# A change to a kernel

A Trainium2 kernel in Tile for eight cores. Each change is traced through the code before it is run; then its result is given, and at the end why.

## The inputs

From the reference program:

~~~python
D_MODEL = 1024
BATCH = 1
SEQ = 512
DEPTH = 1
GRID_W = 64
N_MEM = 256
EPS = 1e-6
ATT_HEADS = 8
ATT_KV_HEADS = 2
ATT_HEAD_DIM = 64
ATT_WIDTH = ATT_HEADS * ATT_HEAD_DIM
KV_WIDTH = ATT_KV_HEADS * ATT_HEAD_DIM
ROPE_THETA = 10000.0
Q_BLOCK = 128
SGU_GROUPS = 4
SGU_WIDTH = 512
SGU_GROUP_CH = SGU_WIDTH // SGU_GROUPS
SGU_CHUNK = 128
IN_COLS = ATT_WIDTH + 2 * KV_WIDTH + 2 * SGU_WIDTH + 2 * D_MODEL
X_HEADS = 4
X_HEAD_DIM = 128
X_WIDTH = X_HEADS * X_HEAD_DIM
N_GROUPS = 4
EXPERTS_PER_GROUP = 4
N_EXPERTS = N_GROUPS * EXPERTS_PER_GROUP
TOP_K = 2
D_EXPERT = 512
kernel_name = "hybrid_gated_gqa_gmlp_hmoe_encoder"
_drawn_inputs = setup_float32
def setup_float32(seed: int = 0) -> dict:
    key = jax.random.key(0)
    ks = iter(jax.random.split(key, 40))
    L = DEPTH
    f32 = jnp.float32
    def nrm(shape, scale):
        return jax.random.normal(next(ks), shape, f32) * scale
    def gain(shape):
        return 1.0 + 0.1 * jax.random.normal(next(ks), shape, f32)
    return {
        'x': nrm((BATCH, SEQ, D_MODEL), 1.0),
        'mem': nrm((BATCH, N_MEM, D_MODEL), 1.0),
        'g_mix': gain((L, D_MODEL)),
        'w_in': nrm((L, D_MODEL, IN_COLS), D_MODEL ** -0.5),
        'g_q': gain((L, ATT_HEAD_DIM)),
        'g_k': gain((L, ATT_HEAD_DIM)),
        'w_att_out': nrm((L, ATT_WIDTH, D_MODEL), ATT_WIDTH ** -0.5),
        'sgu_ln_g': gain((L, SGU_WIDTH)),
        'sgu_ln_b': nrm((L, SGU_WIDTH), 0.02),
        'w_s': nrm((L, SGU_GROUPS, SGU_CHUNK, SGU_CHUNK), 0.5 * SGU_CHUNK ** -0.5),
        'b_s': 1.0 + nrm((L, SGU_GROUPS, SGU_CHUNK), 0.1),
        'w_sgu_out': nrm((L, SGU_WIDTH, D_MODEL), SGU_WIDTH ** -0.5),
        'w_out': nrm((L, D_MODEL, D_MODEL), D_MODEL ** -0.5),
        'g_cross': gain((L, D_MODEL)),
        'g_mem': gain((L, D_MODEL)),
        'w_cq': nrm((L, D_MODEL, X_WIDTH), D_MODEL ** -0.5),
        'w_ckv': nrm((L, D_MODEL, 2 * X_WIDTH), D_MODEL ** -0.5),
        'w_co': nrm((L, X_WIDTH, D_MODEL), X_WIDTH ** -0.5),
        'g_moe': gain((L, D_MODEL)),
        'w_rg': nrm((L, D_MODEL, N_GROUPS), D_MODEL ** -0.5),
        'b_rg': nrm((L, N_GROUPS), 0.01),
        'w_re': nrm((L, D_MODEL, N_EXPERTS), D_MODEL ** -0.5),
        'b_re': nrm((L, N_EXPERTS), 0.01),
        'w_gate': nrm((L, N_EXPERTS, D_MODEL, D_EXPERT), D_MODEL ** -0.5),
        'w_up': nrm((L, N_EXPERTS, D_MODEL, D_EXPERT), D_MODEL ** -0.5),
        'w_down': nrm((L, N_EXPERTS, D_EXPERT, D_MODEL), D_EXPERT ** -0.5),
        'g_final': gain((D_MODEL,)),
    }
def setup_float32(seed=0):
    import zlib
    import numpy as np
    out = dict(_drawn_inputs(seed))
    spreads = {}
    factors = {'g_q': 7.466,
     'g_k': 7.169,
     'sgu_ln_b': 6.183,
     'g_cross': 4.043,
     'b_rg': 20.104,
     'b_re': 12.583}
    for name, (base, spread) in spreads.items():
        noise = np.random.default_rng([zlib.crc32(name.encode()), seed]).standard_normal(out[name].shape)
        drawn = base * np.exp(spread * noise) if base else spread * noise
        out[name] = __import__('jax').numpy.asarray(drawn.astype(out[name].dtype))
    for name, factor in factors.items():
        out[name] = (out[name] * factor).astype(out[name].dtype)
    return out
def setup_inputs():
    return {k: jnp.asarray(v).astype(jnp.bfloat16) for k, v in setup_float32(0).items()}
~~~

## The kernel

This version passes the check below. Parts that the changes do not touch are left out, as marked.

~~~python
import contextlib
import numpy as np
import concourse.bass as bass
from concourse import mybir
from concourse.libnrt import PhysicalAddress
from concourse.replica_groups import get_dma_mask_from_physical, logical_to_physical_core_id
AF = mybir.ActivationFunctionType
OP = mybir.AluOpType
AX = mybir.AxisListType
BF = mybir.dt.bfloat16
F32 = mybir.dt.float32
FR = mybir.dt.float32r
G8 = [list(range(8))]
C8 = ("core_a", "core_b", "hbm")
EPS = 1e-6
CAP = 128
LIM = CAP
def input_shard_spec():
    return {
        "mem": (None, C8, None),
        "w_ckv": (None, None, C8),
        "sgu_ln_g": (None, C8),
        "sgu_ln_b": (None, C8),
        "w_s": (None, ("core_a", "core_b"), None, None),
        "b_s": (None, ("core_a", "core_b"), None),
        "w_gate": (None, C8, None, None),
        "w_up": (None, C8, None, None),
        "w_down": (None, C8, None, None),
    }
def _rope_tables():
    pos = np.arange(512)
    row = (pos // 64).astype(np.float32)
    col = (pos % 64).astype(np.float32)
    inv = (10000.0 ** (-np.arange(16, dtype=np.float32) / 16)).astype(np.float32)
    ang = np.concatenate([row[:, None] * inv, col[:, None] * inv], axis=1)
    t = np.stack([np.cos(ang) * 8.0, np.sin(ang) * 8.0], axis=1).astype(np.float32)
    return np.ascontiguousarray(t.reshape(4, 128, 2, 32).transpose(1, 0, 2, 3))
def kernel(tc, ins, outs):
    nc = tc.nc
    V, A, P, T, SP = nc.vector, nc.scalar, nc.gpsimd, nc.tensor, nc.sync
    with contextlib.ExitStack() as es:
# ... lines 42 to 44 left out
        pr = es.enter_context(tc.psum_pool(name="pr", bufs=1))
        E_ = mybir.EngineType
        es.enter_context(tc.manual_schedule(engines={E_.PE, E_.Activation, E_.DVE, E_.SP}))
        sync_dep = mybir.DependencyInfo(mybir.DependencyClass.Sync, mybir.DependencyReason.DATA)
        flow = []
        def load(out, src, after=None, depth=4):
            d = SP.dma_start(out=out, in_=src)
            if len(flow) >= depth:
                tc.add_manual_dep(d.ins, flow[-depth].ins.name, sync_dep, reason="paced loads")
            if after is not None:
                tc.add_manual_dep(d.ins, after.ins.name, sync_dep, reason="exchange goes first")
            flow.append(d)
            return d
        nosync = mybir.DependencyInfo(mybir.DependencyClass.NoSync, mybir.DependencyReason.DATA)
        last_pool = []
        def po(inst):
            if last_pool:
                tc.add_manual_dep(inst.ins, last_pool[-1].ins.name, nosync, reason="GpSimd order")
            last_pool.append(inst)
            return inst
        def warm(n):
            for _ in range(n):
                mm(wbank[:], ident[:], wz[:], True, True)
        def S(name, shape, dt=BF, tag=None):
            return sb.tile(list(shape), dt, name=name, tag=tag or name)
        def D(name, shape, dt=F32, tag=None):
            return dbl.tile(list(shape), dt, name=name, tag=tag or name.rstrip("0123456789"))
        def PS(name, shape, dt=F32):
            return pp.tile(list(shape), dt, name=name, tag="ps")
        def coll(dst, src, st, **kw):
            with tc.collective(replica_groups=G8, shared_outs=[dst], sems=1, stream=st) as cc:
                (recv,) = cc.sems
                n = cc.remote_dma_broadcast_einops(dst, src, remote_sem=recv, **kw)
                po(cc.last_trigger)
                cc.wait_inc(recv, n, acquire=[dst])
        def mm(out, l, r, start, stop):
            T.matmul(out, l, r, start=start, stop=stop, skip_group_check=True)
        def rsq(ap, p, n):
            po(P.tensor_tensor(ap, ap, nhalf[0:p, 0:n], OP.pow))
        def ptr3(ap, n):
            return ap.unsqueeze(2).to_broadcast([128, ap.shape[1], n])
        wbank = pr.tile([128, 512], F32, name="wbank", tag="wbank")
        ident = S("ident", [128, 128])
# ... lines 88 to 90 left out
        A.dma_start(out=gm8[:], in_=ins["g_mix"][0].rearrange("(k p) -> k p", p=128))
# ... lines 92 to 98 left out
        A.dma_start(out=gqk[:, 0], in_=ins["g_q"][0:1, :].partition_broadcast(128))
        A.dma_start(out=gqk[:, 1], in_=ins["g_k"][0:1, :].partition_broadcast(128))
        A.dma_start(out=m32[:], in_=ins["mem"][0])
        pid = SP.partition_id()
# ... lines 103 to 110 left out
        SP.dma_start(out=rope[:], in_=rope_d[:])
        SP.dma_start(out=gme[:], in_=ins["g_mem"][0].rearrange("(p k) -> p k", p=128))
        wG = S("wG", [128, 8, 256])
        SP.dma_start(out=wG[:], in_=wv[:, :, bass.ds(pid * 256 + 1792, 256)])
# ... lines 115 to 123 left out
        TA = S("TA", [128, 4, 2, 64], F32)
        TB = S("TB", [128, 4, 2, 64], F32)
        wB = S("wB", [128, 8, 5, 64], FR)
        def conv(eng, n):
            return (eng.copy if eng is A else eng.tensor_copy)(wB[:, :, n], wA[:, n])
        def table(eng, a):
            for tab, gg, n in ((TA, gqk, 0), (TB, gsw, 1)):
                for t in range(2):
                    r = eng.tensor_tensor(tab[:, :, a].rearrange("p i (j t) -> p i j t", t=2)[:, :, :, t], rope[:, :, n],
                                          gg[:, a].rearrange("p (j t) -> p j t", t=2)[:, :, t].unsqueeze(1).to_broadcast([128, 4, 32]), OP.mult)
                    if eng is P:
                        po(r)
# ... lines 136 to 138 left out
        def mem_norm():
            jm = D("jm", [128, 1024], BF, tag="jk")
            A.activation(jm[0:32], m32[:], AF.Square, accum_out=mss[:])
            po(P.tensor_scalar(mss[:], mss[:], 1.0 / 1024, EPS, OP.mult, OP.add))
            rsq(mss[:], 32, 1)
            po(P.tensor_tensor(dgf[:], ident[0:32, 0:32], mss[:].to_broadcast([32, 32]), OP.mult))
            po(P.tensor_copy(dgm[:, 0], dgf[:]))
            po(P.tensor_tensor(dgm[:, 1], dgf[:], dgm[:, 0], OP.subtract))
        gv = S("gv", [32, 128])
        V.memset(gv[:], 0.0)
        def load_gain(n, src):
            SP.dma_start(out=gv[n * 8:n * 8 + 8, :], in_=src.rearrange("(k p) -> k p", p=128))
# ... lines 151 to 154 left out
        wckv = S("wckv", [128, 8, 128])
        wAS = S("wAS", [128, 8, 1024])
        def load_as(h, nm, p0):
            load(wAS[p0:p0 + 64, 2 * h:2 * h + 2], ins[nm][0, 128 * h:128 * h + 128].rearrange("(k p) c -> p k c", p=64))
        load_gain(0, ins["g_cross"][0])
        SP.dma_start(out=wsr[:], in_=ins["w_s"][0, 0])
# ... lines 161 to 165 left out
        SP.dma_start(out=lng[:], in_=ins["sgu_ln_g"][0:1, :].partition_broadcast(128))
        load_as(1, "w_att_out", 0)
        SP.dma_start(out=lnb[:], in_=ins["sgu_ln_b"][0:1, :].partition_broadcast(128))
        load_as(1, "w_sgu_out", 64)
        SP.dma_start(out=bsc[:], in_=ins["b_s"][0].rearrange("o p -> p o"))
# ... lines 171 to 175 left out
        SP.dma_start(out=xown[:], in_=x[bass.ds(pid * 64, 64), :])
        wOut = S("wOut", [128, 8, 1024])
        def load_out(h, after=None):
            load(wOut[:, h:h + 1], ins["w_out"][0, 128 * h:128 * h + 128].rearrange("(k p) c -> p k c", p=128), after=after)
# ... lines 180 to 195 left out
        def sumsq(eng, i):
            jk = D(f"jk{i}", [128, 1024], BF, tag="jk")
            if eng is A:
                A.activation(jk[:], xt[i][:], AF.Square, accum_out=ss[:, i:i + 1])
            else:
                V.scalar_tensor_tensor(jk[:], xt[i][:], 1.0, xt[i][:], OP.mult, OP.mult, accum_out=ss[:, i:i + 1])
# ... lines 202 to 223 left out
        mT = S("mT", [128, 8, 256])
# ... lines 225 to 228 left out
        e64 = S("e64", [128, 2, 4], F32)
        V.tensor_scalar(e64[:, 1], mx_[:], 64 * EPS, None, OP.mult)
        V.tensor_scalar(e64[:, 0], mx_[:], 4096 * EPS, None, OP.mult)
        rsm = S("rsm", [128, 4], F32)
        po(P.tensor_tensor(rsm[:], mx_[:], nhalf[:, 0:4], OP.pow))
        wH = S("wH", [128, 8, 256], FR)
        rsh = S("rsh", [128, 4], F32)
        po(P.tensor_scalar(rsh[:], rsm[:], 0.5, None, OP.mult))
        coll(mT[:], mto[:], "m", repeat="R p f -> S p R f")
        po(P.tensor_copy(wH[:, 0:4], wG[:, 0:4]))
        gsv = S("gsv", [128, 4, 64], F32)
        gu = S("gu", [128, 4, 64])
# ... lines 241 to 246 left out
        tq = pr.tile([128, 512], FR, name="tq", tag="res0")
        tk = pr.tile([128, 512], FR, name="tk", tag="res1")
        def normed(b):
            sl = slice(2 * b, 2 * b + 2)
            V.tensor_tensor(qk[:, sl, 1], qk[:, sl, 1], ptr3(ssq[:, 1, sl], 64), OP.mult)
        def turned(i, a):
            T.transpose((tk if a else tq)[0:64, i * 128:(i + 1) * 128], qk[:, i, a], idr[:])
        def half(b, a, cp):
            sl = slice(b * 256, b * 256 + 256)
            cp((kT if a else qT)[:, sl], (tk if a else tq)[0:64, sl])
        gth = [S(f"gth{b}", [128, 2, 256]) for b in range(2)]
        zg0 = wbank[:].rearrange("p (a c) -> p a c", c=256)
        def gate_mm(i, z, ks=range(8)):
            for k in ks:
                mm(z, xT[:, k, i * 128:(i + 1) * 128], wH[:, k], k == 0, k == 7)
        def gate_act(i, z):
            A.activation(gth[i // 2][:, i % 2], z, AF.Tanh, scale=rsh[:, i:i + 1])
        def sq_v(i):
            jv = D(f"jv{i}", [128, 64], tag="jv")
            V.scalar_tensor_tensor(jv[:], gsv[:, i], 1.0, gsv[:, i], OP.mult, OP.mult, accum_out=st[:, i, 1:2])
        def sq_a(i, a, z):
            jq = D(f"js{i}{a}", [128, 64], BF, tag="jq")
            A.activation(jq[:], z[:, a * 64:a * 64 + 64], AF.Square, accum_out=ssq[:, a, i:i + 1])
        def k_pow(lo_, hi_):
            V.tensor_tensor(ssq[:, 1, lo_:hi_], ssq[:, 1, lo_:hi_], e64[:, 1, lo_:hi_], OP.add)
            rsq(ssq[:, 1, lo_:hi_], 128, hi_ - lo_)
        def sgu_v(i):
            A.activation(gsv[:, i], zs[i][:, 128:192], AF.Gelu_apprx_tanh, scale=rsm[:, i:i + 1], accum_out=st[:, i, 0:1])
        def sgu_u(i):
            A.activation(gu[:, i], zs[i][:, 256:320], AF.Gelu_apprx_tanh, scale=rsm[:, i:i + 1])
            A.activation(vb[:, i], zs[i][:, 192:256], AF.Copy, scale=rsm[:, i:i + 1])
        zs = []
        for i in range(4):
            z = PS(f"zA{i}", [128, 320])
            zs.append(z)
            for k in range(8):
                mm(z[:], xT[:, k, i * 128:(i + 1) * 128], wB[:, k].rearrange("p n c -> p (n c)"), k == 0, k == 7)
            if i == 3:
# ... lines 285 to 294 left out
                k_pow(3, 4)
                po(P.tensor_copy(wH[:, 4:8], wG[:, 4:8]))
            t1 = D(f"t1{i}", [128, 2, 64], tag="t1")
            t2 = D(f"t2{i}", [128, 2, 64], tag="t2")
# ... lines 299 to 310 left out
            elif i == 2:
                sgu_v(i)
            else:
                sq_a(3, 0, z)
                sgu_v(3)
                sgu_u(2)
                sgu_u(3)
            V.tensor_tensor(qk[:, i], t1[:], t2[:], OP.add)
            if i in (1, 2):
                k_pow(0 if i == 1 else 2, i + 1)
            if 0 < i < 3:
                sq_v(i - 1)
        A.activation(dum[:], nhalf[:], AF.Exp)
        turned(2, 0)
        gps2 = PS("gps2", [128, 160], BF)
        turned(3, 0)
        T.transpose(gps2[:, 0:32], gv[:], ident[:32, :32])
        T.transpose(gps2[:, 32:160], wsr[:], ident[:])
        normed(1)
        turned(2, 1)
        turned(3, 1)
        gate_mm(0, zg0[:, 0], range(4, 8))
        V.scalar_tensor_tensor(ssq[:, 0], ssq[:, 0], 64.0, e64[:, 0], OP.mult, OP.add)
        sq_v(2)
        sq_v(3)
        half(1, 1, V.tensor_copy)
        half(1, 0, V.tensor_copy)
        stR = S("stR", [128, 8, 8], F32)
        coll(stR[:], st[:].rearrange("p i a -> p (i a)"), "st", repeat="R p f -> S p R f")
        rsq(ssq[:, 0], 128, 4)
        snd1 = S("snd1", [128, 8, 2, 64])
        snd2 = S("snd2", [128, 8, 64])
        PT = S("PT", [128, 4, 512])
        osg = S("osg", [128, 4, 64])
        oT = pr.tile([128, 512], F32, name="oT", tag="res0")
        ssx, pes = [], []
        for i in range(4):
            s = PS(f"s{i}", [128, 512])
            mm(s[:], qT[:, i * 128:(i + 1) * 128], kT[:], True, True)
            ssx.append(s)
        sms = S("sms", [128, 4], F32)
        zg1 = pr.tile([128, 2, 256], F32, name="zg1", tag="res1")
# ... lines 353 to 355 left out
        bsf = S("bsf", [128, 1], F32)
        def gcol(n):
            return gT[:, n * 8:(n + 1) * 8]
        def att_m(i, *between):
            nm = D(f"nm{i}", [128, 1], tag="nm")
            V.tensor_reduce(nm[:], ssx[i][:], AX.X, OP.max)
            for f in between:
                f()
            V.tensor_scalar(nm[:], nm[:], ssq[:, 0, i:i + 1], -1.0, OP.mult, OP.mult)
            pe = dbl.tile([128, 512], BF, name=f"pe{i}", tag="pe", bufs=4)
            A.activation(pe[:], ssx[i][:], AF.Exp, bias=nm[:], scale=ssq[:, 0, i:i + 1], accum_out=sms[:, i:i + 1])
            pes.append(pe)
        def att_d(i):
            tp = PS(f"pt{i}", [128, 4, 128], BF)
            for j in range(4):
                T.transpose(tp[:, j], pes[i][:, j * 128:(j + 1) * 128], ident[:])
            return tp
        dga = S("dga", [128, 4, 128], FR, tag="TA")
        def att_r(i):
            V.reciprocal(sms[:, i:i + 1], sms[:, i:i + 1])
            dg = dga[:, i]
            if i in (0, 2):
                po(P.tensor_tensor(dg, ident[:], sms[:, i:i + 1].to_broadcast([128, 128]), OP.mult))
            elif i == 1:
                V.tensor_scalar(dg, ident[:], sms[:, i:i + 1], None, OP.mult)
            else:
                A.activation(dg, ident[:], AF.Copy, scale=sms[:, i:i + 1])
        def att_b(i):
            mm(rsb[0:64, i * 128:(i + 1) * 128], onr[:, 0:64], dga[:, i], True, True)
        rss = S("rss", [64, 512], F32)
        def att_o(lo_, hi_):
            sl = slice(lo_ * 128, hi_ * 128)
            V.tensor_tensor(snd2[0:64, 2 * lo_:2 * hi_].rearrange("p s t -> p (s t)"), oT[0:64, sl], rss[:, sl], OP.mult)
        def att_c(i, tp, cp):
            cp(PT[:, :, i * 128:(i + 1) * 128], tp[:])
        def att_v(i):
            for j in range(4):
                mm(oT[0:64, i * 128:(i + 1) * 128], vb[:, j], PT[:, j, i * 128:(i + 1) * 128], j == 0, j == 3)
# ... lines 394 to 398 left out
        sts = s4[:].rearrange("p (i a) -> p i a", a=2)
        att_m(0, lambda: V.tensor_copy(wsT[:], gps2[:, 32:160]),
              lambda: V.tensor_copy(gT[:], gps2[:, 0:32]))
        att_m(1, lambda: V.tensor_reduce(s4[:], stR[:].rearrange("p r f -> p f r"), AX.X, OP.add))
        tp0 = att_d(0)
        gate_mm(2, zg1[:, 0])
        V.tensor_scalar(s4[:], s4[:], 1.0 / 512, None, OP.mult)
        po(P.tensor_tensor(vn0[:], gsv[:], sts[:, :, 0:1].to_broadcast([128, 4, 64]), OP.subtract))
        po(P.tensor_tensor(vn0[:], vn0[:], lng[:].unsqueeze(1).to_broadcast([128, 4, 64]), OP.mult))
        att_m(2, lambda: V.tensor_tensor(mu2[:], sts[:, :, 0], sts[:, :, 0], OP.mult),
              lambda: V.tensor_copy(bsf[:], bsc[:]))
        V.tensor_tensor(var[:], sts[:, :, 1], mu2[:], OP.subtract)
        tp1 = att_d(1)
        gate_mm(3, zg1[:, 1], range(0, 4))
        att_m(3, lambda: V.tensor_scalar(var[:], var[:], 0.0, EPS, OP.max, OP.add),
              lambda: att_r(0))
        rsq(var[:], 128, 4)
        tp2 = att_d(2)
        rsb = PS("rsb", [128, 512])
# ... lines 418 to 424 left out
        vm = PS("vm", [128, 4, 64])
        mm(vm[:], wsT[:], lnb[:].unsqueeze(1).to_broadcast([128, 4, 64]), True, False)
        att_v(1)
        att_c(2, tp2, A.copy)
        att_r(2)
        att_r(3)
        V.tensor_tensor(vn[:], vn0[:], ptr3(var[:], 64), OP.mult)
        mm(vm[:], wsT[:], vn[:], False, True)
        gate_act(0, zg0[:, 0])
        gate_act(2, zg1[:, 0])
# ... lines 435 to 439 left out
        A.copy(rss[:], rsb[0:64])
        V.scalar_tensor_tensor(osg[:], vm[:], bsf[:], gu[:], OP.add, OP.mult)
        att_v(3)
        sT = PS("sT", [128, 512], BF)
        for i in range(4):
            T.transpose(sT[64:128, i * 128:(i + 1) * 128], osg[:, i], ident[:])
        att_o(0, 4)
        o_ready = A.copy(snd2[64:128].rearrange("p s t -> p (s t)"), sT[64:128])
        gate_mm(3, zg1[:, 1], range(4, 8))
        kvm = PS("kvm", [128, 8, 32])
        def kv_mm(ks):
            for k in ks:
                mm(kvm[:], wckv[:, k], mT[:].rearrange("p r (k t) -> p r k t", t=32)[:, :, k], k == 0, k == 7)
        kv_mm(range(0, 4))
        gate_act(3, zg1[:, 1])
        res = [pr.tile([128, 4, 64], F32, name="res0", tag="res0")]
        for ct in range(4):
            mm(res[0][:, ct], xown[:, ct * 128:(ct + 1) * 128], ident[:64, :64], ct == 0, False)
        rcv2 = S("rcv2", [128, 8, 64])
        coll(rcv2[:], snd2[:], "o", rearrange="R p S t -> S p R t")
        for a in range(2):
            ps = PS(f"gt{a}", [128, 512], BF)
            for i in range(4):
                T.transpose(ps[:, i * 128:(i + 1) * 128], gth[i // 2][:, i % 2, a * 128:(a + 1) * 128], ident[:])
            g_ready = V.tensor_scalar(snd1[:, :, a], ps[:].rearrange("p (s t) -> p s t", t=64), 0.5, 0.5, OP.mult, OP.add)
        rcv1 = S("rcv1", [128, 8, 2, 64])
        coll(rcv1[:], snd1[:], "g", rearrange="R p S a t -> S p R a t")
        kv_mm(range(4, 8))
        kvs = S("kvs", [128, 256])
        kv_ready = A.copy(kvs[:], kvm[:].rearrange("p r t -> p (r t)"))
        kv = S("kv", [128, 8, 256], tag="wG")
        coll(kv[:], kvs[:], "kv", repeat="R p f -> S p R f")
        for h in range(3, 6):
            load_out(h)
        load_out(6)
        load_out(7)
        wC = S("wC", [128, 8192])
        wCq = wC[:, 0:4096].rearrange("p (k c) -> p k c", c=512)
        wCo = wC[:, 4096:8192].rearrange("p (k c) -> p k c", c=1024)
        for h in range(4):
            load(wCq[:, 2 * h:2 * h + 2], ins["w_cq"][0, 256 * h:256 * h + 256].rearrange("(k p) c -> p k c", p=128), after=(None, o_ready, g_ready, None)[h])
        wg = S("wg", [128, 2, 8, 512])
        wu = S("wu", [128, 2, 8, 512], tag="xT")
        def load_exp(w, nm, e, after=None, hs_=range(4)):
            n = w.shape[2] // 4
            for h in hs_:
                load(w[:, e, h * n:h * n + n], ins[nm][0, e, h * n * 128:(h + 1) * n * 128].rearrange("(k p) f -> p k f", p=128), after=after)
                after = None
        utri = S("utri", [128, 128])
        P.memset(utri[:], 1.0)
        P.affine_select(out=utri[:], in_=utri[:], compare_op=OP.is_gt, fill=0.0, base=0, pattern=[[1, 128]], channel_multiplier=-1)
        onem = S("onem", [128, 1])
        P.memset(onem[:], 1.0 / 1024)
        iot = S("iot", [128, 128])
        P.iota(iot[:], pattern=[[1, 128]], base=1, channel_multiplier=0, allow_small_or_imprecise_dtypes=True)
        res.append(pr.tile([128, 4, 64], F32, name="res1", tag="res1"))
        for ct in range(4):
            mm(res[1][:, ct], xown[:, 512 + ct * 128:640 + ct * 128], ident[:64, :64], ct == 0, False)
        m1 = S("m1", [128, 8, 64], tag="TB")
        m2 = S("m2", [128, 8, 64], tag="xt1")
        mg = S("mg", [128, 8, 64])
        gts = rcv1[:].rearrange("p r a t -> p (r a) t")
        for h in range(2):
            ya = PS(f"ya{h}", [128, 4, 64])
            yb = PS(f"yb{h}", [128, 4, 64])
            for k in range(8):
                for c4 in range(4):
                    ct = 4 * h + c4
                    mm(ya[:, c4], wAS[0:64, k, ct * 128:(ct + 1) * 128], rcv2[0:64, k], k == 0 and c4 == 0, k == 7)
                    mm(yb[:, c4], wAS[64:128, k, ct * 128:(ct + 1) * 128], rcv2[64:128, k], k == 0 and c4 == 0, k == 7)
            hs_ = slice(4 * h, 4 * h + 4)
            V.tensor_tensor(m1[:, hs_], ya[:], gts[:, 4 * h:4 * h + 4], OP.mult)
            V.tensor_tensor(m2[:, hs_], yb[:], gts[:, 8 + 4 * h:12 + 4 * h], OP.mult)
            V.tensor_tensor(mg[:, hs_], m1[:, hs_], m2[:, hs_], OP.add)
        for k in range(4):
            for ct in range(8):
                mm(res[ct // 4][:, ct % 4], wOut[:, k, ct * 128:(ct + 1) * 128], mg[:, k], False, False)
        for h in range(2):
            load(wCo[:, 2 * h:2 * h + 2], ins["w_co"][0, 256 * h:256 * h + 256].rearrange("(k p) c -> p k c", p=128), after=kv_ready if h == 0 else None)
        brt = S("brt", [64, 20])
        SP.dma_start(out=brt[:, 0:4], in_=ins["b_rg"][0:1, :].partition_broadcast(64))
        SP.dma_start(out=brt[:, 4:20], in_=ins["b_re"][0:1, :].partition_broadcast(64))
        wr = S("wr", [128, 8, 20])
        SP.dma_start(out=wr[:, :, 0:4], in_=ins["w_rg"][0].rearrange("(k p) c -> p k c", p=128))
        SP.dma_start(out=wr[:, :, 4:20], in_=ins["w_re"][0].rearrange("(k p) c -> p k c", p=128))
        load_exp(wg, "w_gate", 0)
        load_exp(wu, "w_up", 0, hs_=(0, 1))
        for b in range(2):
            for k in range(4, 8):
                for c4 in range(4):
                    ct = 4 * b + c4
                    mm(res[b][:, c4], wOut[:, k, ct * 128:(ct + 1) * 128], mg[:, k], False, k == 7)
        def split(g, dg_, dq, swap=False):
            def xg_(b):
                V.tensor_tensor(dg_[:, 4 * b:4 * b + 4], res[b][:], g[:, 4 * b:4 * b + 4].unsqueeze(2).to_broadcast([128, 4, 64]), OP.mult)
            def xq_(b):
                A.activation(dq[:, 4 * b:4 * b + 4], res[b][:], AF.Square)
            for f in (xq_, xg_) if swap else (xg_, xq_):
                f(0)
                f(1)
        vmem = S("vmem", [128, 2, 512], tag="xt3")
        vts = []
        def v_turn(mtile):
            ps = PS(f"vt{mtile}", [128, 4, 128], BF)
            for h in range(4):
                T.transpose(ps[:, h], kv[:, 4 + h, mtile * 128:(mtile + 1) * 128], ident[:])
            vts.append(lambda cp: cp(vmem[:, mtile], ps[:].rearrange("p a b -> p (a b)")))
        sc = 128.0 ** -0.5
        xg = S("xg", [128, 8, 64])
        xq = S("xq", [128, 8, 64])
        split(gcol(0), xg, xq)
        qp = PS("qp", [128, 4, 64])
        for k in range(8):
            for h in range(4):
                mm(qp[:, h], wCq[:, k, h * 128:(h + 1) * 128], xg[:, k], k == 0 and h == 0, k == 7)
        rp = PS("rp", [128, 1])
        for hh in range(2):
            for k in range(8):
                mm(rp[hh * 64:hh * 64 + 64], xq[:, k], onem[:, 0:1], k == 0, k == 7)
        rsc = S("rsc", [128, 1], F32)
        qx = S("qx", [128, 4, 64])
        A.copy(qx[:], qp[:])
        V.tensor_scalar(rsc[:], rp[:], EPS, 128.0, OP.add, OP.mult)
        rsq(rsc[:], 128, 1)
        sx = [PS(f"sx{hh}", [128, 256]) for hh in range(2)]
        for h in range(4):
            b0 = (h % 2) * 64
            mm(sx[h // 2][b0:b0 + 64], qx[:, h], kv[:, h], True, True)
        mx = S("mx", [128, 2], F32)
        smx = S("smx", [128, 2], F32)
# ... lines 570 to 580 left out
        for hh in range(2):
            V.reciprocal(smx[:, hh:hh + 1], smx[:, hh:hh + 1])
            V.tensor_scalar(px[:, hh], px[:, hh], smx[:, hh:hh + 1], None, OP.mult)
            tx = PS(f"tx_{hh}", [128, 2, 128], BF)
            for m in range(2):
                T.transpose(tx[:, m], px[:, hh, m * 128:(m + 1) * 128], ident[:])
            if hh == 1:
                vts[1](V.tensor_copy)
            (A.copy if hh == 0 else V.tensor_copy)(pxT[:, hh], tx[:])
        for hh in range(2):
            ox = PS(f"ox{hh}", [128, 2, 64])
            for h2 in range(2):
                h = 2 * hh + h2
                for m in range(2):
                    mm(ox[:, h2], vmem[:, m, h * 128:(h + 1) * 128], pxT[:, hh, m, h2 * 64:h2 * 64 + 64], m == 0, m == 1)
            (A.copy if hh == 0 else V.tensor_copy)(oxs[:, 2 * hh:2 * hh + 2], ox[:])
        for kk in range(2):
            for b in range(2):
                for k in (2 * kk, 2 * kk + 1):
                    for c4 in range(4):
                        ct = 4 * b + c4
                        mm(res[b][:, c4], wCo[:, k, ct * 128:(ct + 1) * 128], oxs[:, k], False, k == 3)
        x3g = S("x3g", [128, 8, 64])
        x3q = S("x3q", [128, 8, 64])
        split(gcol(1), x3g, x3q)
        hs = S("hs", [64, 1024], tag="xt0")
        hps = []
        for b in range(2):
            hp = PS(f"hp{b}", [64, 4, 128], BF)
            for k in range(4):
                T.transpose(hp[:, k], x3g[:, 4 * b + k], ident[:])
            hps.append(hp)
        lg = PS("lg", [64, 20])
        lq = PS("lq", [64, 1])
        for k in range(8):
            mm(lq[:], x3q[:, k], onem[:, 0:1], k == 0, k == 7)
        for k in range(8):
            mm(lg[:], x3g[:, k], wr[:, k], k == 0, k == 7)
# ... lines 619 to 621 left out
        def send_h(b):
            coll(hall[:, b], hs[:, 512 * b:512 * b + 512], f"h{b}", repeat="R (q j) f -> S (R q) j f", sizes=dict(j=4))
        send_h(0)
        cs = S("cs", [64, 18], F32)
        V.tensor_scalar(cs[:, 17:18], lq[:], EPS, None, OP.add)
        po(P.tensor_tensor(cs[:, 16:17], cs[:, 17:18], nhalf[0:64, 0:1], OP.pow))
        send_h(1)
        lo = S("lo", [64, 20], F32)
        V.scalar_tensor_tensor(lo[:], lg[:], cs[:, 16:17], brt[:], OP.mult, OP.add)
        gm = S("gm", [64, 1], F32)
        ngm = S("ngm", [64, 1], F32)
        V.tensor_reduce(gm[:], lo[:, 0:4], AX.X, OP.max)
        gex = S("gex", [64, 4], F32)
        gsum = S("gsum", [64, 1], F32)
        gh = S("gh", [64, 4], F32)
        V.tensor_scalar(gh[:], lo[:, 0:4], gm[:], 1.0, OP.is_equal, OP.subtract)
        V.tensor_scalar(ngm[:], gm[:], -1.0, None, OP.mult)
        A.activation(gex[:], lo[:, 0:4], AF.Exp, bias=ngm[:], accum_out=gsum[:])
        me = S("me", [64, 4, 4], F32)
        V.scalar_tensor_tensor(me[:], gh[:].unsqueeze(2).to_broadcast([64, 4, 4]), 1e30, lo[:, 4:20].rearrange("p (g e) -> p g e", e=4), OP.mult, OP.add)
        m8 = S("m8", [64, 8], F32)
        mef = me[:].rearrange("p g e -> p (g e)")
# ... lines 644 to 650 left out
        V.tensor_scalar(c1[:], mef, m8[:, 1:2], None, OP.is_equal)
        V.tensor_scalar(den[:], e1[:], 1.0, gsum[:], OP.add, OP.mult)
        V.scalar_tensor_tensor(c0[:], c1[:], e1[:], c0[:], OP.mult, OP.add)
        V.reciprocal(den[:], den[:])
        c_ready = V.tensor_scalar(cs[:, 0:16], c0[:], den[:], None, OP.mult)
        cw = S("cw", [128, 4, 18], F32)
        coll(cw[:], cs[:], "c", repeat="R (q j) f -> S (R q) j f", sizes=dict(j=4))
        A.activation(dum[:], nhalf[:], AF.Silu)
        wd = S("wd", [128, 2, 4, 1024], tag="wOut")
# ... lines 660 to 668 left out
        pos = PS("pos", [128, 4, 2])
        mm(pos[:].rearrange("p j e -> p (j e)"), utri[:], msk[:].rearrange("p j e -> p (j e)"), True, False)
        for j in range(3):
            n = 3 - j
            mm(pos[:, j + 1:4], ones[:], msk[:, j:j + 1].to_broadcast([128, n, 2]), False, j == 2)
        warm(3)
        psel = S("psel", [128, 4, 2], F32)
        V.scalar_tensor_tensor(psel[:], pos[:], 1.0, msk[:], OP.add, OP.mult)
        wm = S("wm", [128, 4, 2])
        Pr = S("Pr", [128, 4, 2, CAP], tag="rope")
        for j in range(4):
            for e in range(2):
                pr_ = (P if j == 3 else V).tensor_scalar(Pr[:, j, e], iot[:, 0:CAP], psel[:, j, e:e + 1], cw[:, j, 16:17], OP.is_equal, OP.mult)
                if j == 3:
                    po(pr_)
# ... lines 684 to 686 left out
        for j in range(4):
            for dt in range(8):
                mm(gas[dt // 2][:, dt % 2], hall[:, dt // 4, j, dt % 4 * 128:(dt % 4 + 1) * 128], Pr[:, j].rearrange("p e c -> p (e c)"), j == 0 and dt % 2 == 0, j == 3)
        for d2 in range(4):
            dst = xe[:, 2 * d2:2 * d2 + 2].rearrange("p a e c -> p a (e c)")
            if d2 % 2 == 0:
                V.tensor_copy(dst, gas[d2][:])
            else:
                A.copy(dst, gas[d2][:])
        fall = S("fall", [64, 7, 1024], tag="wC")
        po(P.memset(fall[:].rearrange("p a b -> p (a b)").bitcast(F32), 0.0))
        ye = S("ye", [128, 2, 1024], tag="PT")
        PwT = S("PwT", [128, 2, 512], tag="snd1")
        gus = []
        sw = S("sw", [128, 2], F32)
        wps_ = PS("swp", [128, 66])
        mk16 = S("mk16", [128, 4, 16])
        V.tensor_scalar(mk16[:], cw[:, :, 0:16], 0.0, None, OP.is_gt)
        cn16 = S("cn16", [128, 16], F32)
        cnf = S("cnf", [128, 1], F32)
        cni = S("cni", [128, 1], mybir.dt.int32)
        for e in range(2):
            gp = PS(f"gp{e}", [128, 4, CAP])
            up = PS(f"up{e}", [128, 4, CAP])
            for z, w in ((gp, wg), (up, wu)):
                for n in range(32):
                    f, k = (n % 4, n // 4) if z is gp and e == 0 else (n // 8, n % 8)
                    mm(z[:, f], w[:, e, k, f * 128:(f + 1) * 128], xe[:, k, e], n == 0, k == 7)
            sg = D(f"sg{e}", [128, 4, CAP], BF, tag="sg")
            A.activation(sg[:], gp[:], AF.Silu)
            he = D(f"he{e}", [128, 4, CAP], BF, tag="he")
            V.tensor_tensor(he[:], sg[:], up[:], OP.mult)
            gus.append(he)
            if e == 0:
                for e_ in range(2):
                    tp = PS(f"pw{e_}", [128, 4, 128], BF)
                    for j in range(4):
                        T.transpose(tp[:, j], Pr[:, j, e_], ident[:])
                    V.tensor_copy(PwT[:, e_], tp[:].rearrange("p a b -> p (a b)"))
                    for j in range(4):
                        mm(wps_[:, e_:e_ + 1], Pr[:, j, e_], wm[:, j, e_:e_ + 1], j == 0, j == 3)
                mm(wps_[:, 2:66], ones[:], mk16[:].rearrange("p j e -> p (j e)"), True, True)
                V.tensor_copy(sw[:], wps_[:, 0:2])
                V.tensor_reduce(cn16[:], wps_[:, 2:66].rearrange("p (j e) -> p e j", e=16), AX.X, OP.add)
                V.tensor_reduce(cnf[:], cn16[:], AX.X, OP.max)
                V.tensor_copy(cni[:], cnf[:])
        for e in range(2):
            for h in range(2):
                yp = PS(f"yp{e}{h}", [128, 512])
                for f in range(4):
                    mm(yp[:], gus[e][:, f], wd[:, e, f, h * 512:(h + 1) * 512], f == 0, f == 3)
                if h == 0:
                    V.tensor_scalar(ye[:, e, 0:512], yp[:], sw[:, e:e + 1], None, OP.mult)
                else:
                    A.activation(ye[:, e, 512:1024], yp[:], AF.Copy, scale=sw[:, e:e + 1])
        pieces = ((0, 2), (2, 4), (4, 6), (6, 7), (7, 8))
        def combine(n, ye, PwT, between=None):
            rcvs = []
            spare = ("mT", "wckv", "wH", "xg", "xq")
            for h, (d0, d1) in enumerate(pieces):
                snd3 = S(f"snd3{h}{n}", [128, 8, d1 - d0, 64], tag="wB" if h == 2 else f"snd3{h}")
                rcv3 = S(f"rcv3{h}{n}", [128, 8, (d1 - d0) * 64], tag=spare[h] if n else f"rcv3{h}")
                for dt in range(d0, d1):
                    ps = PS(f"sc{dt}{n}", [128, 4, 8, 16])
                    for e in range(2):
                        mm(ps[:].rearrange("p j s q -> p (j s q)"), ye[:, e, dt * 128:(dt + 1) * 128], PwT[:, e], e == 0, e == 1)
                    src = ps[:].rearrange("p j s q -> p s q j")
                    dst = snd3[:, :, dt - d0].rearrange("p s (q j) -> p s q j", j=4)
                    if dt % 2 == 0:
                        V.tensor_copy(dst, src)
                    else:
                        A.copy(dst, src)
                coll(rcv3[:], snd3[:].rearrange("p s a t -> p s (a t)"), f"y{h}", rearrange="R p S f -> S p R f")
                rcvs.append(rcv3)
            for h, (d0, d1) in enumerate(pieces):
                if h == 2 and between:
                    between()
                for r in range(8):
                    mm(res[d0 // 4][:, d0 % 4:(d1 - 1) % 4 + 1].rearrange("p a t -> p (a t)"), ident[:], rcvs[h][:, r], False, r == 7)
        half = min(64, LIM)
        passes = ((LIM, 64), (LIM + half, CAP), (2 * LIM + half, CAP), (3 * LIM + half, 64))
        def again(p):
            base, w = passes[p]
            pse = S(f"pse{p}", [128, 4, 2], F32, tag="pse")
            V.tensor_scalar(pse[:], psel[:], float(-base), None, OP.add)
            Pq = S(f"Pq{p}", [128, 4, 2, w], tag="rope")
            for j in range(4):
                for e in range(2):
                    V.tensor_scalar(Pq[:, j, e], iot[:, 0:w], pse[:, j, e:e + 1], cw[:, j, 16:17], OP.is_equal, OP.mult)
            xq_ = S(f"xe{p}", [128, 8, 2, w], tag="xe")
            for d2 in range(4):
                ga = PS(f"ga{d2}_{p}", [128, 2, 2 * w])
                for dd in range(2):
                    dt = 2 * d2 + dd
                    for j in range(4):
                        mm(ga[:, dd], hall[:, dt // 4, j, dt % 4 * 128:(dt % 4 + 1) * 128], Pq[:, j].rearrange("p e c -> p (e c)"), j == 0, j == 3)
                dst = xq_[:, 2 * d2:2 * d2 + 2].rearrange("p a e c -> p a (e c)")
                if d2 % 2 == 0:
                    V.tensor_copy(dst, ga[:])
                else:
                    A.copy(dst, ga[:])
            PqT = S(f"PqT{p}", [w, 2, 512], tag="snd1")
            swq = S(f"sw{p}", [w, 2], F32, tag="sw")
            yq = S(f"ye{p}", [w, 2, 1024], tag="PT")
            hes = []
            for e in range(2):
                gp = PS(f"gp{e}_{p}", [128, 4, w])
                up = PS(f"up{e}_{p}", [128, 4, w])
                for z, wt in ((gp, wg), (up, wu)):
                    for f in range(4):
                        for k in range(8):
                            mm(z[:, f], wt[:, e, k, f * 128:(f + 1) * 128], xq_[:, k, e], f == 0 and k == 0, k == 7)
                sg = D(f"sg{e}_{p}", [128, 4, w], BF, tag="sg")
                A.activation(sg[:], gp[:], AF.Silu)
                he = D(f"he{e}_{p}", [128, 4, w], BF, tag="he")
                V.tensor_tensor(he[:], sg[:], up[:], OP.mult)
                hes.append(he)
                if e == 0:
                    wq = PS(f"swp{p}", [w, 2])
                    for e_ in range(2):
                        tp = PS(f"pw{e_}_{p}", [w, 4, 128], BF)
                        for j in range(4):
                            T.transpose(tp[:, j], Pq[:, j, e_], ident[:])
                        V.tensor_copy(PqT[:, e_], tp[:].rearrange("p a b -> p (a b)"))
                        for j in range(4):
                            mm(wq[:, e_:e_ + 1], Pq[:, j, e_], wm[:, j, e_:e_ + 1], j == 0, j == 3)
                    V.tensor_copy(swq[:], wq[:])
            for e in range(2):
                for h in range(2):
                    yp = PS(f"yp{e}{h}_{p}", [w, 512])
                    for f in range(4):
                        mm(yp[:], hes[e][:, f], wd[:, e, f, h * 512:(h + 1) * 512], f == 0, f == 3)
                    if h == 0:
                        V.tensor_scalar(yq[:, e, 0:512], yp[:], swq[:, e:e + 1], None, OP.mult)
                    else:
                        A.activation(yq[:, e, 512:1024], yp[:], AF.Copy, scale=swq[:, e:e + 1])
            combine(f"b{p}", yq, PqT)
            if p + 1 < len(passes):
                more(p + 1)
        def more(p):
            with tc.If(full > passes[p][0], preferred_fallthrough_block=False):
                again(p)
        full = nc.values_load(cni[0:1, 0:1], engines=[E_.PE, E_.Activation, E_.DVE, E_.Pool, E_.SP], min_val=0, max_val=512)
        def final(n):
            x4g = S(f"x4g{n}", [128, 8, 64], tag="x4g")
            x4q = S(f"x4q{n}", [128, 8, 64], tag="x4q")
            split(gcol(3), x4g, x4q, swap=True)
            rf = PS(f"rf{n}", [64, 1])
            fps = []
            for b in range(2):
                fp = PS(f"fp{b}{n}", [64, 4, 128], BF)
                if b == 1:
                    for k in range(8):
                        mm(rf[:], x4q[:, k], onem[:, 0:1], k == 0, k == 7)
                for k in range(4):
                    T.transpose(fp[:, k], x4g[:, 4 * b + k], ident[:])
                fps.append(fp)
            rfs = S(f"rfs{n}", [64, 1], F32, tag="rfs")
            V.tensor_scalar(rfs[:], rf[:], EPS, None, OP.add)
            rsq(rfs[:], 64, 1)
            fu = S(f"fu{n}", [64, 1024], tag="xt0")
            for b in range(2):
                V.tensor_copy(fu[:, 512 * b:512 * b + 512], fps[b][:].rearrange("p a b -> p (a b)"))
            fo = S(f"fo{n}", [64, 1024], tag="xt2")
            for b in range(2):
                V.tensor_scalar(fo[:, 512 * b:512 * b + 512], fu[:, 512 * b:512 * b + 512], rfs[:], None, OP.mult)
            return fo
        combine("", ye, PwT, lambda: more(0))
        fo = final("")
        o3 = outs[0][0].rearrange("(r t) f -> t r f", r=8)
        SP.dma_start(out=o3[:, 0], in_=fo[:])
        with tc.collective(replica_groups=G8, shared_outs=[fall[:]], sems=2, stream="f") as cc:
            for arm in tc.SwitchCoreId([E_.Pool], n=512):
                r = arm.logical % 8
                home = logical_to_physical_core_id(arm.logical - r, arm.node_id_4, trn_type="TRN2")
                pa = PhysicalAddress.from_phys(home, node_id=arm.node_id_4)
                for b in range(2):
                    if r:
                        cc.remote_dma(fall[:, r - 1, 512 * b:512 * b + 512], fo[:, 512 * b:512 * b + 512], remote_sem=cc.sems[b],
                                      pid=pa.pnc, routing_id=pa.rid, dma_engine_mask=get_dma_mask_from_physical(arm.pa.phys, home))
                if not r:
                    cc.wait_entry_barrier(synchronizes=[])
                    chip = [logical_to_physical_core_id(arm.logical + q, arm.node_id_4, trn_type="TRN2") for q in range(1, 8)]
                    n = sum(bin(get_dma_mask_from_physical(q, home)).count("1") for q in chip)
                    for b in range(2):
                        cc.wait_inc(cc.sems[b], n, acquire=[fall[:, :, 512 * b:512 * b + 512]])
        for b in range(2):
            SP.dma_start(out=o3[:, 1:8, 512 * b:512 * b + 512], in_=fall[:, :, 512 * b:512 * b + 512])
~~~

## The check

Each version is built for the chip and then run in the instruction-level simulator with its race detector on. The run must end, and the outputs must be finite and agree with the reference within bounds. A version can fail by a data race, a semaphore race, a deadlock, NaN or inf, wrong values, a read of memory that it has not written, or a refusal by the build. The simulator fills memory that was never written with NaN and refuses most reads of bytes that still belong to an earlier tile. Tile gives a tile its slot at its first write; tiles of one tag take their slots in the order in which the code first writes them, while other ready work may be reordered; a deadlock over slots is found when the kernel is built.

## Change 1, to the kernel above

~~~diff
--- before.py
+++ after.py
@@ -740,7 +740,7 @@
                 else:
                     A.activation(ye[:, e, 512:1024], yp[:], AF.Copy, scale=sw[:, e:e + 1])
         pieces = ((0, 2), (2, 4), (4, 6), (6, 7), (7, 8))
-        def combine(n, ye, PwT, between=None):
+        def combine(n, ye, PwT):
             rcvs = []
             spare = ("mT", "wckv", "wH", "xg", "xq")
             for h, (d0, d1) in enumerate(pieces):
@@ -758,9 +758,10 @@
                         A.copy(dst, src)
                 coll(rcv3[:], snd3[:].rearrange("p s a t -> p s (a t)"), f"y{h}", rearrange="R p S f -> S p R f")
                 rcvs.append(rcv3)
-            for h, (d0, d1) in enumerate(pieces):
-                if h == 2 and between:
-                    between()
+            return rcvs
+        def add(rcvs, lo, hi):
+            for h in range(lo, hi):
+                d0, d1 = pieces[h]
                 for r in range(8):
                     mm(res[d0 // 4][:, d0 % 4:(d1 - 1) % 4 + 1].rearrange("p a t -> p (a t)"), ident[:], rcvs[h][:, r], False, r == 7)
         half = min(64, LIM)
@@ -820,12 +821,16 @@
                         V.tensor_scalar(yq[:, e, 0:512], yp[:], swq[:, e:e + 1], None, OP.mult)
                     else:
                         A.activation(yq[:, e, 512:1024], yp[:], AF.Copy, scale=swq[:, e:e + 1])
-            combine(f"b{p}", yq, PqT)
-            if p + 1 < len(passes):
-                more(p + 1)
+            add(combine(f"b{p}", yq, PqT), 0, 5)
+            more(p + 1)
         def more(p):
-            with tc.If(full > passes[p][0], preferred_fallthrough_block=False):
+            if p == len(passes):
+                tail(p)
+                return
+            with tc.If(full > passes[p][0], preferred_fallthrough_block=False) as cmp:
                 again(p)
+            with cmp.Else():
+                tail(p)
         full = nc.values_load(cni[0:1, 0:1], engines=[E_.PE, E_.Activation, E_.DVE, E_.Pool, E_.SP], min_val=0, max_val=512)
         def final(n):
             x4g = S(f"x4g{n}", [128, 8, 64], tag="x4g")
@@ -851,24 +856,28 @@
             for b in range(2):
                 V.tensor_scalar(fo[:, 512 * b:512 * b + 512], fu[:, 512 * b:512 * b + 512], rfs[:], None, OP.mult)
             return fo
-        combine("", ye, PwT, lambda: more(0))
-        fo = final("")
         o3 = outs[0][0].rearrange("(r t) f -> t r f", r=8)
-        SP.dma_start(out=o3[:, 0], in_=fo[:])
-        with tc.collective(replica_groups=G8, shared_outs=[fall[:]], sems=2, stream="f") as cc:
-            for arm in tc.SwitchCoreId([E_.Pool], n=512):
-                r = arm.logical % 8
-                home = logical_to_physical_core_id(arm.logical - r, arm.node_id_4, trn_type="TRN2")
-                pa = PhysicalAddress.from_phys(home, node_id=arm.node_id_4)
-                for b in range(2):
-                    if r:
-                        cc.remote_dma(fall[:, r - 1, 512 * b:512 * b + 512], fo[:, 512 * b:512 * b + 512], remote_sem=cc.sems[b],
-                                      pid=pa.pnc, routing_id=pa.rid, dma_engine_mask=get_dma_mask_from_physical(arm.pa.phys, home))
-                if not r:
-                    cc.wait_entry_barrier(synchronizes=[])
-                    chip = [logical_to_physical_core_id(arm.logical + q, arm.node_id_4, trn_type="TRN2") for q in range(1, 8)]
-                    n = sum(bin(get_dma_mask_from_physical(q, home)).count("1") for q in chip)
+        def tail(p):
+            add(rcvs, 2, 5)
+            fo = final(f"_{p}")
+            SP.dma_start(out=o3[:, 0], in_=fo[:])
+            with tc.collective(replica_groups=G8, shared_outs=[fall[:]], sems=2, stream="f") as cc:
+                for arm in tc.SwitchCoreId([E_.Pool], n=512):
+                    r = arm.logical % 8
+                    home = logical_to_physical_core_id(arm.logical - r, arm.node_id_4, trn_type="TRN2")
+                    pa = PhysicalAddress.from_phys(home, node_id=arm.node_id_4)
                     for b in range(2):
-                        cc.wait_inc(cc.sems[b], n, acquire=[fall[:, :, 512 * b:512 * b + 512]])
-        for b in range(2):
-            SP.dma_start(out=o3[:, 1:8, 512 * b:512 * b + 512], in_=fall[:, :, 512 * b:512 * b + 512])
+                        if r:
+                            cc.remote_dma(fall[:, r - 1, 512 * b:512 * b + 512], fo[:, 512 * b:512 * b + 512], remote_sem=cc.sems[b],
+                                          pid=pa.pnc, routing_id=pa.rid, dma_engine_mask=get_dma_mask_from_physical(arm.pa.phys, home))
+                    if not r:
+                        cc.wait_entry_barrier(synchronizes=[])
+                        chip = [logical_to_physical_core_id(arm.logical + q, arm.node_id_4, trn_type="TRN2") for q in range(1, 8)]
+                        n = sum(bin(get_dma_mask_from_physical(q, home)).count("1") for q in chip)
+                        for b in range(2):
+                            cc.wait_inc(cc.sems[b], n, acquire=[fall[:, :, 512 * b:512 * b + 512]])
+            for b in range(2):
+                SP.dma_start(out=o3[:, 1:8, 512 * b:512 * b + 512], in_=fall[:, :, 512 * b:512 * b + 512])
+        rcvs = combine("", ye, PwT)
+        add(rcvs, 0, 2)
+        more(0)
~~~

### Trace

1. The hunks, in order.
   - `combine` loses `between` and its add loop, and now returns `rcvs`. Its colls, `snd3*` and `rcv3*` tags are unaltered.
   - New `add(rcvs, lo, hi)` issues the identity matmuls into `res[0]`/`res[1]` (tags res0, res1).
   - `again(p)` ends with `add(combine(...), 0, 5)` and an unconditional `more(p + 1)`.
   - `more(p)` gains a stop at `p == len(passes)` that calls `tail(4)`, and an `Else` that calls `tail(p)`.
   - The end of the kernel becomes `tail(p)`: three adds, `final`, the first store, the "f" collective and the two stores of `fall`.
   - The main path is now `rcvs = combine(...)`, `add(rcvs, 0, 2)`, `more(0)`.

2. Paths through the nest. `passes` has four entries with bases 128, 192, 320 and 448 (`half` = 64), and widths 64, 128, 128, 64.
   - full = 100: the If on 128 fails, and its Else runs `tail(0)`.
   - full = 250: `again(0)`, then `again(1)` because 250 > 192; 250 > 320 fails, so `tail(2)` runs.
   - full = 500: all four passes run, and `more(5 - 1)` takes the early return into `tail(4)`.

   Each path holds exactly one tail. `with cmp.Else()` stands directly after its If, as the construct demands. No path ends without a store.

3. Is any receive piece added twice or never? The main path adds pieces 0 and 1, covering columns 0:2 and 2:4 of `res[0]`. `tail` runs `add(rcvs, 2, 5)`: h=2 gives `res[1][:, 0:2]`, h=3 gives (6,7), so `res[1][:, 2:3]`, and h=4 gives (7,8), so `res[1][:, 3:4]`. Each takes r = 0..7 with start False. An overflow pass adds all five of its own pieces. The old loop called `between()` at h == 2, so the old sequence was pieces 0, 1, overflow, then 2, 3, 4. The new sequence is identical, fp32 order included.

4. Do the names bind? `tail` reads `rcvs` from the kernel's scope. That name is assigned by `rcvs = combine("", ye, PwT)` before `more(0)` is called. The local `rcvs` in `combine` is separate, and `again` passes its result as an argument. `o3` is assigned before `tail` runs. `cmp` is local to each call of `more`. All bound.

5. Accumulation bits. The Trainium skill's PSUM page says that a `first_mm` matmul clears the written bits of the whole bank on the quadrants touched. Does a new matmul start a group in the bank of `res`? `add` passes False throughout. `final` starts groups only in `rf` and transposes into `fp`, both "ps" tiles, while `res0` and `res1` are in `pr`. Two live tiles do not share a bank, so the bits of `res` stay set from the xown matmuls.

6. Who writes `rcv32`, `rcv33` and `rcv34` before the tail reads them? Each `coll` contains `cc.wait_inc(recv, n, acquire=[dst])`, traced in `combine` before any If. The readers are now inside an arm instead of after it. The tracked dependency on the acquire goes with them, whichever arm runs. In an overflow pass the receive tiles take tags "mT", "wckv", "wH", "xg", "xq" through `spare`, so they do not overwrite the slots of the main `rcv32`, `rcv33` and `rcv34`, which stay live until the tail. Closed.

7. Sends in an overflow pass reuse `snd30`, `snd31`, "wB" and so on. The first sends are ordered by the slot release as previously, since the main `combine` still issues its sends before the If.

8. Slots for five tails. Tracing goes innermost first: `tail(4)`, then the Else arms 3, 2, 1, 0. `x4g_4`, `x4g_3`, ... share tag "x4g" with one shape; `fu` uses "xt0", `fo` uses "xt2". In each arm `x4g` is written by V, read by PE and done; `fu` is read by V only; `fo` is read by SP and by the remote DMA. No arm's tile is read in a later arm, so no tile holds its slot while a later one is needed. A first write in `tail(0)` may name a predecessor in an arm that did not run. Whether the wait is satisfied there depends on how the builder joins the arms of an If and its Else. That construct is offered as a general one, and nothing printed shows it failing. This remains a risk, not a fault. SBUF does not grow: every new name has an old tag, or replaces an equal one such as "rfs".

9. GpSimd ordering. `rsq` in `final` calls `po`, which adds a NoSync edge to `last_pool[-1]`. In `tail(3)` that instruction is the `rsq` of `tail(4)`, in the opposite arm. A NoSync edge carries no semaphore, and the opposite arm precedes in program order, so no cycle arises. Edges out of a conditional were already present, from the old `final("")` to the last trigger in `again(3)`.

10. Do all eight cores take one arm? `full` comes from `cni`, from `cnf`, from the maximum over `cn16`, which counts `cw[:, :, 0:16] > 0` over all 512 tokens and all 16 experts. `cw` is the result of a broadcast with eight equal receivers. The `ones` matmul makes every partition hold the sum, and row 0 is loaded. The counts are small integers, hence exact. All cores agree, so a sender in the "f" collective always meets its home in the same copy of the code.

11. The "f" collective itself. Home waits on `cc.sems[b]` for the count over seven peers, and each peer issues one `remote_dma` per b. Only one copy runs, so the increments of different copies cannot mix. `fall` was set by `P.memset` on the main path; the shared output keeps arrivals behind it. The y collectives already run inside `tc.If`, so triggers and waits in an arm are not new; `SwitchCoreId` nested in an arm is, though it names only Pool, which is among the engines given `full`.

12. Stores. The `o3[:, 0]` store reads `fo` after V's two writes. The two later stores read `fall` by halves after the acquire. These stay on SP in the same arm, and SP is in the `values_load` list. Nothing is left after the Ifs that would read a tile of an arm.

13. Weighing. No certain fault was found in values, bounds, bits or semaphores. The riskiest new access is the reading of `fo` by the "f" collective within an Else arm, with tags shared across exclusive arms. The line closing its cross-core side is `coll(cw[:], cs[:], "c", ...)`, which makes `full` equal everywhere. If something fails, a build refusal or a wait on an arm that was not taken is the likeliest form. The forecast is a pass.

Verdict before the run: it passes the check (chance of passing: 73 in 100).

### Result

The version deadlocked.

~~~text
concourse.bass_interp.DeadlockException: Deadlock detected!
Core 0, ins I-1527, BassTileConditionalBlock from kernel.py::830 deadlocked waiting for instruction I-6411, InstTensorTensor from kernel.py::83 to start in instruction I-1527
Core 0, ins I-8665, BassTilePoolBoundary (release boundary of pool pr) from kernel.py::41 deadlocked waiting for instruction I-7517, InstMatmult from kernel.py::81 to complete in instruction I-8665
Core 0, ins I-8665, BassTilePoolBoundary (release boundary of pool pr) from kernel.py::41 deadlocked waiting for instruction I-2206, InstMatmult from kernel.py::81 to complete in instruction I-8665
Core 0, ins I-8665, BassTilePoolBoundary (release boundary of pool pr) from kernel.py::41
~~~

## Trying a fix

Step 9 found this edge and cleared it wrongly. The block I-1527 at line 830 waits for I-6411, the `rsq` of line 83, to start: `po` in an `Else` points into the If arm of the same block. The message is cut. A repair must start the `Else` from the trigger before the If.

~~~diff
--- before.py
+++ after.py
@@ -828,6 +828,8 @@
                 tail(p)
                 return
+            before = last_pool[-1]
             with tc.If(full > passes[p][0], preferred_fallthrough_block=False) as cmp:
                 again(p)
+            last_pool.append(before)
             with cmp.Else():
                 tail(p)
~~~

The `rsq` in each `Else` now follows the last trigger traced before its own If, so no block waits on an instruction that it holds, at any of the four depths. The printed message gives the block I-1527 only this one wait, which speaks against a like cycle over slots. Still open are the cut part of the message, the tags shared by the five tails, and the five copies of collective "f". A pass is somewhat likelier than not. Chance of passing: 64 in 100.

The patched version passed the check.

The run confirms that the order edges into the opposite arm caused the deadlock: restarting the list at each `Else` removed it. The "must" before the patch is too strict: any `Else` whose order edges stay out of the opposite arm would avoid this wait. It also shows no cycle over the tags that the five tails share. Which overflow arms ran is not shown. The patch cures the fault and gives up nothing of the change: each `Else` still follows the GpSimd work before its If. The `SwitchCoreId` arms call no `po`, so no other printed place needs it.

## Why change 1 failed

Tile schedules an If with its Else as one unit (language rule), so what an instruction in an arm waits for outside that arm, the whole block waits for, and an edge between the arms turns back on the block. A NoSync edge needs no semaphore to do this. Before the change there was no `Else`, and `fo = final("")` came after the whole nest, so its edge left a finished block.

On a chip. The build stops while the instructions are being ordered, so no program exists and nothing reaches a chip.

The trace in hindsight. Step 9 held the fault and closed it: "A NoSync edge carries no semaphore, and the opposite arm precedes in program order, so no cycle arises." It assumed that only a semaphore wait can block, and that single instructions are ordered across the arms. Its comparison with the old `final("")` also fails: that edge came from outside the block, the new one from its other arm.

The printed code sufficed. `last_pool` is one Python list with no reset per arm; running it over the nest gives four cross-arm edges, `tail(3)` to `tail(4)` down to `tail(0)` to `tail(1)`.

Step 8 raised the arms only for tag slots and left that as a risk; the patched version keeps those tags and passes. Step 13 then ranked the reading of `fo` as riskiest, though it named a build refusal as a likely form. The arithmetic of steps 2 and 3 stands.

To carry over. When code with a hand-made order chain such as `po` moves into both arms of an If/Else, run the chain's list through the trace order: an edge from one arm to the other makes the conditional block, scheduled as a unit, wait for its own contents, even if the edge is NoSync. Start the chain in the Else from its last entry before the If.
